# A change to a kernel

A Trainium2 kernel in raw Bass. Each change is traced through the code before it is run; then its result is given, and at the end why.

## The inputs

From the reference program:

~~~python
D_MODEL = 1024
BATCH = 1
SEQ = 256
DEPTH = 1
HEAD_DIM = 64
RWKV_HEADS = 8
RWKV_WIDTH = RWKV_HEADS * HEAD_DIM
MOBA_HEADS = 8
MOBA_WIDTH = MOBA_HEADS * HEAD_DIM
DECAY_LORA = 64
AAA_LORA = 64
GATE_LORA = 160
MOBA_BLOCK = 256
MOBA_TOPK = 3
Q_CHUNK = 64
ROT_DIM = HEAD_DIM // 4
ROPE_THETA = 500000.0
D_FF = 2816
CONV_WIDTH = 3
NORM_EPS = 1e-6
GN_EPS = 64e-5
N_BRANCH = 2
RWKV_IN = 3 * RWKV_WIDTH + DECAY_LORA + AAA_LORA + GATE_LORA
MOBA_IN = 3 * MOBA_WIDTH
GATE_IN = N_BRANCH * D_MODEL
IN_COLS = RWKV_IN + MOBA_IN + GATE_IN
DEPTH_2 = 2
CHUNK = 64
Q_BLOCK = 128
N_MIXERS = 2
N_HEADS = 16
D_ATT = N_HEADS * HEAD_DIM
SSM_GROUP = 16
D_SSM = D_MODEL
N_GROUPS = D_SSM // SSM_GROUP
STATE = 64
_FF_RAW = -(-8 * D_MODEL // 3)
D_FF_2 = -(-_FF_RAW // 256) * 256
N_FOX = (DEPTH_2 + 1) // 2
N_S5 = DEPTH_2 // 2
EPS = 1e-6
DT_MIN = 1e-3
DT_MAX = 1e-1
_drawn_inputs = setup_inputs
def setup_inputs(seed=0):
    out = dict(first_inputs(seed))
    for name, value in second_inputs(seed + 1).items():
        if name != "x":
            out[name + "_2"] = value
    return out
def setup_inputs(seed=0):
    import zlib
    import numpy as np
    out = dict(_drawn_inputs(seed))
    spreads = {}
    factors = {'w_decay_up': 5.408,
     'rwkv_ln_g': 5.681,
     'rwkv_ln_b': 4.033,
     'q_norm_g': 8.0,
     'k_norm_g': 8.0,
     'ffn_conv_b': 3.472,
     'fox_q_gain_2': 4.602,
     'fox_k_gain_2': 4.59,
     's5_lam_re_2': 8.0,
     's5_c_re_2': 2.684,
     's5_c_im_2': 2.681,
     'mix_post_gain_2': 2.981,
     'ffn_pre_gain_2': 2.71,
     'ffn_post_gain_2': 3.9}
    for name, (base, spread) in spreads.items():
        noise = np.random.default_rng([zlib.crc32(name.encode()), seed]).standard_normal(out[name].shape)
        drawn = base * np.exp(spread * noise) if base else spread * noise
        out[name] = jnp.asarray(drawn.astype(out[name].dtype))
    for name, factor in factors.items():
        out[name] = (out[name] * factor).astype(out[name].dtype)
    return out
~~~

## The kernel

This version passes the check below. Parts that the changes do not touch are left out, as marked.

~~~python
from contextlib import ExitStack
import numpy as np
import concourse.bass as bass
from concourse import mybir
ALU = mybir.AluOpType
ACT = mybir.ActivationFunctionType
F32 = mybir.dt.float32
F32R = mybir.dt.float32r
BF16 = mybir.dt.bfloat16
I32 = mybir.dt.int32
AX = mybir.AxisListType.X
P = 128
S = 256
# ... lines 14 to 55 left out
NVEC = _n
# ... lines 57 to 62 left out
NCON = _n
# ... lines 64 to 113 left out
def order_of_work():
# ... lines 115 to 145 left out
    def stream(name, nk, acts, after=None, banks=None):
# ... lines 147 to 150 left out
        def use(n, kp, j, sub, done):
# ... lines 152 to 154 left out
            emit("product", name, n, k, j, banks[j].name, acts.name, acts.k0, first, last, done,
                 both_sides(acts.tok[k])[j], banks[j].free if first else ())
# ... lines 157 to 220 left out
    def to_acts(src, ready, acts, nk, gain=None, k0=0, extra=(), kbs=None):
        for kb in kbs or range(nk // 2):
            b, p, k = bank(), new(), k0 + 2 * kb
            emit("to_acts", p, src, kb, acts.name, acts.k0 + k, gain and (gain[0], gain[1] + k), b.name, b.free,
                 [kb_of(ready[j], kb) for j in range(2)], extra)
            acts.tok[k] = acts.tok[k + 1] = ("lo_of", p, 1)
            if gain is not None:
                acts.tok[k] = ("lo_of", p, 0)
# ... lines 229 to 247 left out
    def flat(ready):
        return tuple(e for part in ready for e in part) if isinstance(ready, list) else (ready,)
# ... lines 250 to 260 left out
    def take(dst, name, j, c0, w, func, b, extra=()):
        assert norm["tok"] is not None
        emit("take", dst, name, j, c0, w, func, b.name, norm["tok"], extra)
# ... lines 264 to 292 left out
    def heads_T(src, dst, nt_, ready, gain=None, extra=(), kbs=None):
# ... lines 294 to 299 left out
        return tuple(toks)
# ... lines 301 to 352 left out
    def take_z(name, dst, w, mu0):
        tiles = [(i, min(P, w - i * P)) for i in range((w + P - 1) // P)]
        done = ()
        for kb in range(0, len(tiles), 2):
# ... lines 357 to 360 left out
            zb_free[ib] = tuple(("z", name, kb, sub) for sub in range(n))
# ... lines 362 to 461 left out
    attention("m", 8, qk_t, tuple(("take", "mv", j) for j in range(2)), fill)
# ... lines 463 to 545 left out
    def residual(stage, names, nk, acts, first, between=None):
# ... lines 547 to 549 left out
        banks = whole(stream(names[0], nk, acts))
# ... lines 551 to 554 left out
        whole(stream(names[1], nk, acts, {(0, TAIL - 1): lambda b_: add(1, 0, b_), (1, 1): lambda b_: first(),
# ... lines 556 to 562 left out
    def conv_tiles(i, n, a_dst, a_name, ca, b_dst, b_name, cb):
        held = {}
        def across(u):
            held[u] = (bank(), bank())
            for part, b, dst, name, c0 in ((0, held[u][0], a_dst, a_name, ca), (1, held[u][1], b_dst, b_name, cb)):
                b.held = True
                emit("conv_T", i, u, part, dst, name, c0, b.name, b.free)
# ... lines 570 to 608 left out
    x2_all = tuple(e for j in range(2) for c in range(2) for e in x2[j][c])
# ... lines 610 to 613 left out
    def postnorm(names, nk, acts, then=None, begun=None, beside_tail=lambda banks: None):
# ... lines 615 to 633 left out
        banks = whole(begun or stream(names[0], nk, acts))
# ... lines 635 to 638 left out
        banks = whole(stream(names[1], nk, acts, {(0, 0): beside_tail, (0, 1): biases, (0, TAIL - 1): half_way, (1, 2): lambda b_: first()}))
        take_in(1, 1, banks)
        close(1)
        gain_free[0] = tuple(("post_times", i, c, j) for c in range(2) for j in range(2))
        norm["h"] = tuple(("post", i, c, j) for c in range(2) for j in range(2))
# ... lines 644 to 671 left out
    def forget_gates():
# ... lines 673 to 678 left out
        emit("forget_mm", b.name, b.free, tuple(e for k in range(8) for e in both_sides(main.tok[k])))
# ... lines 680 to 765 left out
    fox_ready = tuple(qk_t) + (("forget_q",), ("forget_part", 2), ("chead",))
    attention("f", 16, fox_ready, tuple(("take", f"fv{c}", j) for c in range(2) for j in range(2)), step4, q_o)
# ... lines 768 to 772 left out
    x3_all = tuple(e for j in range(2) for c in range(2) for e in x3[j][c])
# ... lines 774 to 848 left out
    def drive(m_):
        bs = [bank() for _ in range(4)]
        emit("drive", m_, [b.name for b in bs], [b.free for b in bs], tuple(u_t[m_]))
# ... lines 852 to 859 left out
    def near(m_, banks):
# ... lines 861 to 881 left out
    turn(1)
    emit("s5_add", 1)
    next(g)
    turn(2)
    turn(3)
    banks = whole(g)
    for j in range(2):
        take("h", "si1", j, 512, 512, "Copy", banks[j])
    emit("s5_scan", 0)
    near(0, si_banks)
    u_t[1].extend(heads_T("h", "uT", 8, us_ready, kbs=[2, 3]))
    emit("s5_add", 2)
    emit("s5_scan", 1)
    drive(1)
    emit("s5_add", 3)
    emit("s5_states", 0)
    emit("s5_scan", 2)
    emit("s5_states", 1)
    emit("s5_scan", 3)
    emit("s5_states", 2)
    emit("s5_states", 3)
    turn(4)
    emit("s5_add", 4)
    emit("s5_far", 0, [b.name for b in y_banks[0]])
    near(1, banks)
    turn(5)
    emit("s5_add", 5)
    turn(6)
    turn(7)
    split_next()
    parts(0)
    parts(1)
    emit("s5_scan", 4)
    emit("s5_add", 6)
    emit("s5_scan", 5)
    emit("s5_add", 7)
    emit("s5_states", 4)
    split_next()
    emit("s5_scan", 6)
    emit("s5_states", 5)
    sg = [stream("sg0", 8, main, banks=si_banks)]
    next(sg[0])
    next(sg[0])
    emit("s5_scan", 7)
    emit("s5_states", 6)
    b2 = [bank() for _ in range(2)]
    for b in b2:
        b.held = True
    sg.append(stream("sg1", 8, main, banks=b2))
    next(sg[1])
    emit("s5_states", 7)
    next(sg[1])
    emit("s5_far", 1, [b.name for b in y_banks[1]])
    parts(2)
    parts(3)
    def sigmoids(c, banks):
        for j in range(2):
            emit("glu_gate", c, j, banks[j].name)
            banks[j].free = (("glu_gate", c, j),)
            banks[j].held = False
    def gated(kb):
        b = bank()
        emit("glu", kb, b.name, b.free)
        b.free = (("glu_y", kb),)
        main.tok[2 * kb] = main.tok[2 * kb + 1] = ("glu_lo", kb)
    sigmoids(0, whole(sg[0]))
    next(sg[1])
    gated(0)
    gated(1)
    sigmoids(1, whole(sg[1]))
    soon.append(lambda: (gated(2), gated(3)))
    x5, second = postnorm(["so0", "so1"], 8, main, ("ffn_pre", 8))
    x6, _ = swiglu(1, second)
    for c in range(2):
        for j in range(2):
            emit("store", c, j, x6[j][c])
    return order
class Tiles:
    pass
def place(nc, ctx):
# ... lines 962 to 980 stand in the diff
            t.bank[kind, i] = ctx.enter_context(nc.psum_tensor(f"{kind}ps{i}", [P, 512], F32))
    t.acts = {"a": (a_hi, a_lo)}
    with ExitStack() as s1:
        arena = sb("arena", [P, 101 * 256], F32, s1)
        def view(kb, n):
            at0 = int(round(kb * 256))
            return arena[:, at0:at0 + n]
        def halves(kb, n=1024):
            return view(kb, n).rearrange("p (j c) -> p j c", j=2)
        def quarters(kb, n=1024):
            return view(kb, n).rearrange("p (t s) -> p t s", t=4)
        t.yb, t.gates = halves(0), halves(4, 4096)
        t.mq, t.mk, t.mqT, t.mkT, t.mv = halves(4), halves(8), quarters(12), quarters(16), halves(20)
        t.mprob = [view(24, 384), view(25.5, 384)] + [sb(f"mprob{i}", [P, 384], F32, s1)[:, :] for i in (2, 3)]
        t.mprobT = [view(42, 384), sb("mprobT1", [P, 384], F32, s1)[:, :]]
        t.sq = view(30, 512)
        t.rt = view(32, 512).rearrange("p (a n) -> p a n", a=4)
        t.qkg = sb("qkg", [P, 4, 64], F32, s1)
        t.posi = sb("posi", [P, 2], I32, s1)
        t.rope = sb("rope", [P, 6, 2, 8], F32, s1)
        t.mrs = sb("mrs", [P, 32], F32, s1)
        t.mss = t.st[:, 8:40].rearrange("p (i j h) -> p i j h", i=2, j=2)
        t.mrr = t.mrs[:, :].rearrange("p (i j h) -> p i j h", i=2, j=2)
        t.zr, t.zk, t.zv = (quarters(52 + 4 * i) for i in range(3))
        t.lor = view(64, 768).rearrange("p (t s) -> p t s", t=3)
        t.zt = halves(67)
        t.zb = [view(kb, 514).rearrange("p (k s) -> p k s", k=2) for kb in (71, 73.25)]
        t.AR = t.h[:, :, :].rearrange("p j c -> p (j c)").rearrange("p (t c a s) -> p t c a s", t=4, c=2, a=2)
        t.btl, t.ktl = (view(kb, 1024).rearrange("p (t c s) -> p t c s", t=4, c=2) for kb in (28, 32))
        t.Vt = view(36, 1024).rearrange("p (c n) -> p c n", c=2)
        t.Bt, t.Kt = view(40, 512), view(42, 512)
        t.bon, t.gg = quarters(44), quarters(48)
        t.cs = view(76, 1032).rearrange("p (n s) -> p n s", n=8)
        t.Wp = view(80.25, 1032).rearrange("p (n s) -> p n s", n=8)
        t.Wn = view(84.5, 1024).rearrange("p (n s) -> p n s", n=8)
        t.av, t.kk, t.tm = quarters(88.5), quarters(92.5), quarters(96.5)
        t.wlora = view(36, 1024)
        t.wda, t.wgu = t.wlora[:, 0:512], t.wlora[:, 512:1024]
        t.wg2 = view(40, 512)[0:32, :]
        t.r8 = sb("r8", [8, S], F32, s1)
        t.fac = sb("fac", [P, 2, 4], F32, s1)
        t.mmx, t.mnb = sb("mmx", [P, 4, 2], F32, s1), sb("mnb", [P, 4, 2], F32, s1)
        t.msum = sb("msum", [P, 2, 8], F32, s1)
        t.wp1 = t.Wp[:, :, 1:P + 1].rearrange("p (t c) s -> p t c s", t=4)
        t.wp0 = t.Wp[:, :, 0:P].rearrange("p (t c) s -> p t c s", t=4)
        t.wn = t.Wn[:, :, :].rearrange("p (t c) s -> p t c s", t=4)
        t.Sm = view(52, 4096).rearrange("p (h a s) -> p h a s", h=8, a=4)
        t.TT = view(72, 1024).rearrange("p (h s) -> p h s", h=8)
        t.M1 = view(76, 512).rearrange("p (h s) -> p h s", h=8)
        t.Ao = [[view(kb, 512).rearrange("p (h s) -> p h s", h=4) for kb in pair] for pair in ((80, 82), (68, 70))]
        t.RU, t.U = view(84, 512), view(86, 512)
        t.S0 = view(88, 256).rearrange("p (t v) -> p t v", t=4)
# ... lines 1033 to 1039 stand in the diff
        t.aT = [sb(f"aT{i}", [P, 2, S], F32, s3) for i in range(2)]
        t.cv = [sb(f"cv{i}", [P, 2, S], F32, s3) for i in range(2)]
    t.gain = sb("gain0", [P, D])
    t.sqj = sb("sqj", [P, 512])
    with ExitStack() as s4:
        t.fq, t.fk, t.fv, t.fgt = (sb(name, [P, 2, D], F32, s4) for name in ("fq", "fk", "fv", "fgt"))
        t.wf = sb("wf", [P, 8, 16], F32, s4)
        t.wfh, t.wfl = sb("wfh", [P, 8, 8, 16], F32R, s4), sb("wfl", [P, 8, 8, 16], F32R, s4)
        t.fprob = [sb(f"fprob{i}", [P, 384], F32, s4)[:, :] for i in range(4)]
        t.fprobT = [sb(f"fprobT{i}", [P, 384], F32, s4)[:, :] for i in range(2)]
        t.fc = sb("fc", [16, 4, S], F32, s4)
        t.cqt = sb("cqt", [P, 2, 16], F32, s4)
        t.frs = sb("frs", [P, 2, 16], F32, s4)
        t.fmx, t.fnb = sb("fmx", [P, 4, 2], F32, s4), sb("fnb", [P, 4, 2], F32, s4)
        t.fgq = sb("fgq", [P, 1], F32, s4)
        t.cparts = sb("cparts", [P, S], BF16, s4)
        t.chead = sb("chead", [P, 16], BF16, s4)
        t.cone = sb("cone", [P, 16], F32, s4)
        t.fss, t.frr = sb("fss", [P, 64], F32, s4), sb("frr", [P, 64], F32, s4)
        t.fs4 = t.fss[:, :].rearrange("p (i j h) -> p i j h", i=2, j=2)
        t.fr4 = t.frr[:, :].rearrange("p (i j h) -> p i j h", i=2, j=2)
        t.fqT, t.fkT = sb("fqT", [P, 8, S], F32, s4), sb("fkT", [P, 8, S], F32, s4)
    with ExitStack() as s6:
        rot = sb("rot", [P, 4096], F32, s6)
        t.ct, t.stb = (rot[:, 2048 * i:2048 * i + 2048].rearrange("p (i j) -> p i j", i=32) for i in range(2))
        t.tmp512 = [rot[:, 512 * i:512 * i + 512] for i in range(4)]
        t.tmp1024 = [rot[:, 1024 * i:1024 * i + 1024].rearrange("p (k g) -> p k g", k=8) for i in range(4)]
        t.pr = sb("pr", [P, 16, 32], F32, s6)
        t.bt = [sb(f"bt{i}", [P, 8, 2, P], F32, s6) for i in range(4)]
        rdc = sb("rdc", [P, 1024], F32, s6)
        t.rd = [rdc[:, 512 * i:512 * i + 512] for i in range(2)]
        old = CON_AT["bones"]
        t.cc = [sb("cc0", [P, 32, 2, 16], F32, s6)] + [a.rearrange("p (i r c) -> p i r c", i=32, r=2) for a in (t.con[:, old:old + 1024], rdc[:, :])]
        t.bT = [a.rearrange("p (k r c) -> p k r c", k=2, r=2) for a in (t.con[:, old + 1024:old + 1536], t.sqj[:, :])]
        t.eye4 = t.con[:, old + 1536:old + 1568]
        t.skip = t.con[:, old + 1568:old + 1824].rearrange("p (k c) -> p k c", k=8)
        with ExitStack() as s5:
            hidden("f1", s5)
        over = sb("over", [P, 11264], F32, s6)
        t.cp = [over[:, c0:c0 + 3072].rearrange("p (i r k c) -> p i r k c", i=16, r=2, k=3) for c0 in (0, 5632)]
        t.cp3 = over[:, 3072:5120].rearrange("p (i r c) -> p i r c", i=32, r=2)
        t.near = [over[:, c0:c0 + 384].rearrange("p (k d c) -> p k d c", k=4, d=3) for c0 in (5120, 10752)]
        t.uT = over[:, 8704:10752].rearrange("p (k s) -> p k s", k=8)
    with ExitStack() as s5:
        hidden("f2", s5)
    t.sg = [t.h[:, :, 512 * i:512 * (i + 1)] for i in range(2)]
    t.src = {"x": t.x, "h": t.h, "yb": t.yb, "fq": t.fq, "fk": t.fk, "sg0": t.sg[0], "sg1": t.sg[1], "mq": t.mq, "mk": t.mk}
    t.dst = {"mq": t.mq, "mk": t.mk, "mv": t.mv, "zt": t.zt, "gates": t.gates, "at0": t.at[0], "at1": t.at[1], "sg0": t.sg[0], "sg1": t.sg[1],
             "fq": t.fq, "fk": t.fk, "fv": t.fv, "fgt": t.fgt, "h": t.h}
    t.turned = {"mqT": t.mqT, "mkT": t.mkT, "fqT": t.fqT, "fkT": t.fkT, "uT": t.uT}
    t.z = {"lor": t.lor, "zk": t.zk, "zr": t.zr, "zv": t.zv}
    return t
def vcol(t, name, i=0, rows=P):
    return t.vec[0:rows, VEC_AT[name] + i:VEC_AT[name] + i + 1]
def vcols(t, name, n):
    return t.vec[:, VEC_AT[name]:VEC_AT[name] + n]
def const(t, name, n):
    return t.con[:, CON_AT[name]:CON_AT[name] + n]
def heads(ap, n):
    return ap.rearrange("p (h d) -> p h d", h=n)
def wide(ap, n):
    return ap.unsqueeze(2).to_broadcast([ap.shape[0], ap.shape[1], n])
def by2(ap):
    return ap.rearrange("p (k s) -> p k s", k=2)
def by4(ap):
    return ap.rearrange("p (h s) -> p h s", h=4)
def over4(ap):
    return ap.unsqueeze(1).to_broadcast([P, 4, P])
def s5_unit(t, n):
    m_, q = n // 4, n % 4
    flat = t.bt[q][:, :, :, :].rearrange("p k r g -> p (k r g)")[:, 1024 * m_:1024 * m_ + 1024]
    a, b = (flat[:, 512 * i:512 * i + 512].rearrange("p (k r j) -> p k r j", k=4, r=2) for i in range(2))
    tt = slice(16 * m_ + q, 16 * m_ + q + 13, 4)
    cosines, sines = (x[:, tt, :].unsqueeze(2).to_broadcast([P, 4, 2, 64]) for x in (t.ct, t.stb))
    return a, b, flat, cosines, sines, tt
def sync_program(eng, nc, t, s, m, A, out, order):
    sp = Waiter(eng)
    do = {}
    def part(f):
        do[f.__name__] = f
        return f
    def wait_all(events):
        for e in events:
            sp.wait_ge(*m.at(*e))
    def fetch(dst, src, sem, *event):
        nc.sync.dma_start(dst, src).then_inc(m.done(sem, *event, by=16), 16)
    @part
    def ident_load():
        fetch(t.con[:, 0:P], A["ident"], s.ident, "ident")
    @part
    def vec_load():
        fetch(t.vec[:, :], A["vec"], s.con, "con")
    @part
    def x_load(c):
        cols = slice(c * 512, (c + 1) * 512)
        for j in range(2):
            fetch(t.x[:, j, cols], A["x"][j * P:(j + 1) * P, cols], s.x[c, j], "x_in", c, j)
    @part
    def tables():
        fetch(t.con[:, P:NCON], A["con"], s.tab, "con_rest")
        fetch(t.maskw[:, :], A["mask"], s.tab, "tab")
    @part
    def load(n):
        name, kp, w = SLABS[n]
        if n >= NR:
            sp.wait_ge(*m.at("slab", n - NR))
        fetch(t.raw[n % NR][:, 0:2 * w], A["w_" + name][kp], s.raw[n % NR], "raw", n)
    @part
    def moba_loads():
        fetch(t.qkg[:, :, :], A["qkg"], s.att, "gains")
        fetch(t.posi[:, :], A["posi"], s.att, "moba_in")
    @part
    def lora_loads():
        fetch(t.wlora, A["wlora"], s.lora, "wlora")
        fetch(t.wg2, A["wg2"], s.lora, "lora")
    @part
    def load_gain(i, free):
        wait_all(free)
        fetch(t.gain[:, :], A["post"][i:i + 1, :].to_broadcast([P, D]), s.gain, "post_gain", i)
    @part
    def fox_start(x2):
        wait_all(x2)
        fetch(t.wf[:, :, :], A["wf"], s.wf, "wf")
    @part
    def s5_loads(x3):
# ... lines 1165 to 1176 left out
def scalar_program(eng, nc, t, s, m, A, order):
# ... lines 1178 to 1198 left out
    def to_acts(p, src, kb, acts, k, gain, b, freed, ready, extra):
        hi = t.acts[acts][0]
# ... lines 1201 to 1205 left out
        act.wait_ge(*m.at("con"))
# ... lines 1207 to 1210 left out
    def turn_side(p, j, kb, gname, g0, b, freed, ready):
        hi = t.acts["a"][0]
# ... lines 1213 to 1218 left out
    def square_sum(r, j, waits):
        wait_all(waits)
        activate(t.h[:, j, :], t.x[:, j, :], ACT.Square, accum_out=t.st[:, j:j + 1]).then_inc(m.done(s.act_out, "square_sum", r, j), 1)
    @part
    def take(dst, name, j, c0, w, func, b, r, extra):
# ... lines 1224 to 1227 left out
        activate(t.dst[dst][:, j, c0:c0 + w], t.bank[b][:, 0:w], f, scale=t.st[:, 2 + j:3 + j]).then_inc(m.done(s.act_out, "take", name, j), 1)
# ... lines 1229 to 1361 left out
    def y_scale(kb, b, freed):
        act.wait_ge(*m.at("y", kb))
        act.wait_ge(*m.at("grp", "g3", 1))
        activate(t.acts["a"][0][:, 4 + 2 * kb:6 + 2 * kb, :], t.Y[:, 2 * kb:2 * kb + 2, :], ACT.Copy).then_inc(m.done(s.act_out, "y_hi", kb), 1)
# ... lines 1366 to 1375 left out
    def conv_hi(i, u):
        k = 4 * i + 2 * u
        act.wait_ge(*m.at("conv_gate", i, u))
        activate(t.acts["f0"][0][:, k:k + 2, :], t.cv[u][:, :, :], ACT.Copy).then_inc(m.done(s.act_out, "conv_hi", i, u), 1)
    last_square = []
    @part
    def post_square(i, name, c, j, b):
# ... lines 1383 to 1385 left out
        activate(t.sqj[:, :], t.bank[b][:, :], ACT.Square, accum_out=t.st[:, 40 + 2 * j + c:41 + 2 * j + c]).then_inc(
# ... lines 1387 to 1389 left out
    def root_table(i):
        act.wait_ge(*m.at("eps", 3))
        activate(t.st[:, 54:55], t.eps[:, 0:1], ACT.Sqrt, bias=t.eps[:, 0:1], scale=1.0).then_inc(m.done(s.act_out, "root_table", i), 1)
    @part
    def post_root(i, j):
        act.wait_ge(*m.at("post_square", i, 1, j))
        act.wait_ge(*m.at("post_bias", i, j))
        activate(t.st[:, 48 + j:49 + j], t.st[:, 41 + 2 * j:42 + 2 * j], ACT.Sqrt, bias=t.st[:, 50 + j:51 + j], scale=1.0 / D).then_inc(
# ... lines 1398 to 1424 left out
    def s5_columns(i, x3):
        if i == 0:
            act.wait_ge(*m.at("con"))
# ... lines 1428 to 1457 left out
    def c_spread(k):
        act.wait_ge(*m.at("c_power", k))
        act.wait_ge(*m.at("slab", SLABS.index(("0dn1", 5, 512))))
        for g in range(2):
            rows, cols = slice(64 * g, 64 * g + 64), slice(16 * g, 16 * g + 16)
            for m_ in range(2):
                activate(t.cp[m_][rows, :, :, k, cols], t.cc[k][rows, 16 * m_:16 * m_ + 16, :, :], ACT.Copy).then_inc(
# ... lines 1465 to 1472 left out
    def k_table(m_, b):
        act.wait_ge(*m.at("k_skip", m_))
        activate(t.near[m_][:, :, 1:3, :], by4(t.bank[b][:, :])[:, :, 32:96].rearrange("p k (d c) -> p k d c", d=2), ACT.Copy).then_inc(
# ... lines 1476 to 1485 left out
    def s5_parts(kb, b):
# ... lines 1487 to 1491 left out
        activate(t.acts["a"][0][:, 2 * kb:2 * kb + 2, :], y2, ACT.Copy).then_inc(m.done(s.act_out, "s5_hi", kb), 1)
# ... lines 1493 to 1497 left out
    def glu(kb, b, freed):
        act.wait_ge(*m.at("glu_y", kb))
        activate(t.acts["a"][0][:, 2 * kb:2 * kb + 2, :], t.uT[:, 2 * kb:2 * kb + 2, :], ACT.Copy).then_inc(m.done(s.act_out, "glu_hi", kb), 1)
# ... lines 1501 to 1503 left out
def vector_program(eng, nc, t, s, m, order):
# ... lines 1505 to 1540 left out
    def to_acts(p, src, kb, acts, k, gain, b, freed, ready, extra):
        hi, lo = t.acts[acts]
# ... lines 1543 to 1552 left out
    def turn_side(p, j, kb, gname, g0, b, freed, ready):
        hi, lo = t.acts["a"]
# ... lines 1555 to 1560 left out
    def root(r):
        for j in range(2):
            dve.wait_ge(*m.at("square_sum", r, j))
        rsqrt(t.st[:, 2:4], t.st[:, 0:2], 2, 1.0 / D, 1e-6, "root", r)
# ... lines 1565 to 1598 left out
    def head_roots(kind, i):
        dve.wait_ge(*m.at("head_sums", kind, i, 0 if kind == "m" else 1, 1))
        if kind == "m":
            rsqrt(t.mrs[:, 16 * i:16 * i + 16], t.st[:, 8 + 16 * i:24 + 16 * i], 16, 1.0 / 64, 1e-6, "head_roots", "m", i)
# ... lines 1603 to 1727 left out
    def pair_scores(c, i, banks, freed):
# ... lines 1729 to 1735 left out
        for u in range(2):
            d = t.Sm[:, 2 * i + u].rearrange("p (w a) s -> p w (a s)", w=2)
            dve.wait_ge(*m.at("pair", c, i, u))
# ... lines 1739 to 1807 left out
    def y_low(kb):
        hi, lo = t.acts["a"]
# ... lines 1810 to 1847 left out
    def conv_lo(i, u):
        hi, lo = t.acts["f0"]
# ... lines 1850 to 1861 left out
    def post_bias(i, j):
        dve.wait_ge(*m.at("post_square", i, 0, j))
        V.tensor_scalar(t.st[:, 50 + j:51 + j], t.st[:, 40 + 2 * j:41 + 2 * j], 1.0 / D, 1e-6, ALU.mult, ALU.add).then_inc(
            m.done(s.dve_out, "post_bias", i, j), 1)
    @part
    def post_root(i, j):
        a, xh, y, tt = (t.st[:, c + j:c + j + 1] for c in (44, 52, 48, 56))
        dve.wait_ge(*m.at("post_square", i, 1, j))
        V.tensor_tensor(a, t.st[:, 40 + 2 * j:41 + 2 * j], t.st[:, 41 + 2 * j:42 + 2 * j], ALU.add).then_inc(m.done(s.dve_out, "post_sum", i, j), 1)
# ... lines 1871 to 1877 left out
        V.scalar_tensor_tensor(t.st[:, 46 + j:47 + j], tt, 1.5, y, ALU.add, ALU.mult).then_inc(m.done(s.dve_out, "post_root", i, j), 1)
    @part
    def post_add(i, c, j):
# ... lines 1881 to 1883 left out
        V.scalar_tensor_tensor(xs, hs, t.st[:, 46 + j:47 + j], xs, ALU.mult, ALU.add).then_inc(m.done(s.dve_out, "post", i, c, j), 1)
    @part
    def gate_up(dst, name, up, j, c0, w, b):
# ... lines 1887 to 1889 left out
        V.scalar_tensor_tensor(d, t.bank[b][:, c0:c0 + w], t.st[:, 2 + j:3 + j], d, ALU.mult, ALU.mult).then_inc(
# ... lines 1891 to 2038 left out
    def c_power3():
# ... lines 2040 to 2050 left out
        for g in range(2):
            rows, cols = slice(64 * g, 64 * g + 64), slice(16 * g, 16 * g + 16)
            V.tensor_tensor(t.cp3[rows, :, 0, cols], re[rows], by_im[rows], ALU.add).then_inc(m.done(s.dve_out, "c3_re", g), 1)
            V.tensor_tensor(t.cp3[rows, :, 1, cols], im[rows], by_re[rows], ALU.subtract).then_inc(
# ... lines 2055 to 2074 left out
    def k_table(m_, b):
        dve.wait_ge(*m.at("k_build", 2 * m_ + 1))
        dve.wait_ge(*m.at("skip_weights"))
        V.tensor_tensor(t.near[m_][:, :, 0, :], by4(t.bank[b][:, :])[:, :, 0:32], t.skip[:, 4 * m_:4 * m_ + 4, :], ALU.add).then_inc(
# ... lines 2079 to 2105 left out
    def s5_parts(kb, b):
        hi, lo = t.acts["a"]
# ... lines 2108 to 2111 left out
    def glu(kb, b, freed):
        hi, lo = t.acts["a"]
# ... lines 2114 to 2122 left out
def gpsimd_program(eng, nc, t, s, m, order):
# ... lines 2124 to 2221 left out
    def fox_start(x2):
        wait_all(x2)
        G.memset(t.cparts[:, :], 0.0).then_inc(m.done(s.pool_out, "cparts0"), 1)
        G.tensor_tensor(t.cone[:, :], t.con[:, 0:16], t.con[:, 32:48], ALU.add).then_inc(m.done(s.pool_out, "cone"), 1)
        pool.wait_ge(*m.at("cone"))
        G.tensor_tensor(t.chead[:, :], t.cone[:, :], t.con[:, 64:80], ALU.add).then_inc(m.done(s.pool_out, "chead"), 1)
    @part
    def c_zero():
        pool.wait_ge(*m.at("slab", SLABS.index(("0dn1", 5, 512))))
        for m_ in range(2):
            for g in range(2):
                rows, cols = slice(64 * g, 64 * g + 64), slice(16 - 16 * g, 32 - 16 * g)
                pool.wait_ge(*m.last(s.pool_out))
                G.memset(t.cp[m_][rows, :, :, :, cols].rearrange("p i r k c -> p (i r k) c"), 0.0).then_inc(m.done(s.pool_out, "c_zero", m_, g), 1)
        pool.wait_ge(*m.at("c_zero", 1, 1))
    @part
    def c_power3():
        pool.wait_ge(*m.at("grp", "0dn1", 1))
        for g in range(2):
            rows, cols = slice(64 * g, 64 * g + 64), slice(16 - 16 * g, 32 - 16 * g)
            pool.wait_ge(*m.last(s.pool_out))
            G.memset(t.cp3[rows, :, :, cols], 0.0).then_inc(m.done(s.pool_out, "c3_zero", g), 1)
# ... lines 2244 to 2250 left out
    def s5_angle(g, i):
        c, st = t.ct[:, 8 * g:8 * g + 8, :], t.stb[:, 8 * g:8 * g + 8, :]
        if i == 0:
            pool.wait_ge(*m.at("b_power", 0))
            G.tensor_tensor(st, wide(t.pr[:, 13, 8 * g:8 * g + 8], 64), const(t, "iota", 64).unsqueeze(1).to_broadcast([P, 8, 64]),
                            ALU.mult).then_inc(m.done(s.pool_out, "angle", g), 1)
        elif i == 1:
            pool.wait_ge(*m.at("angle_round", g))
            G.tensor_tensor(st, st, c, ALU.subtract).then_inc(m.done(s.pool_out, "angle_rest", g), 1)
    @part
    def s5_skip():
        i4 = [t.con[:, 32 * q:32 * q + 32] for q in range(4)]
# ... lines 2263 to 2283 left out
def tensor_program(eng, nc, t, s, m, order):
# ... lines 2285 to 2293 left out
    def turn(o, i, n=P):
        return T.transpose(o, i, t.con[0:n, 0:n])
    @part
    def product(name, n, k, j, b, acts, k0, first, last, done, ready, freed):
        w, sub = SLABS[n][2], k % 2
        wh, wl = (a[:, sub * w:(sub + 1) * w] for a in (t.whi[n % NH], t.wlo[n % NR]))
        xh, xl = (a[:, k0 + k, j * P:(j + 1) * P] for a in t.acts[acts])
# ... lines 2301 to 2322 left out
    def to_acts(p, src, kb, acts, k, gain, b, freed, ready, extra):
# ... lines 2324 to 2452 left out
    def pair_scores(c, i, banks, freed):
        pe.wait_ge(*m.at("ar", 3))
        pe.wait_ge(*m.at("ktl", 3))
        for n_, keys in enumerate((t.btl, t.ktl)):
            for u in range(2):
# ... lines 2458 to 2461 left out
                if n_:
                    mm.then_inc(m.done(s.pe_side, "pair", c, i, u), 1)
# ... lines 2464 to 2594 left out
    def conv_T(i, u, which, dst, name, c0, b, freed):
        wait_all(freed)
        for sub in range(2):
            for j in range(2):
                k = c0 + (2 * u + sub) * P
# ... lines 2600 to 2603 left out
    def forget_mm(b, freed, ready):
# ... lines 2605 to 2607 left out
        o, (ah, al) = t.bank[b][:, 0:S], t.acts["a"]
# ... lines 2609 to 2615 left out
    def forget_row(b, r):
        pe.wait_ge(*m.at("root", r))
        for j in range(2):
            mm = T.matmul(t.bank[b][0:16, S + j * P:S + (j + 1) * P], t.st[:, 2 + j:3 + j].to_broadcast([P, 16]), t.con[:, 0:P], start=True, stop=True)
# ... lines 2620 to 2628 left out
    def a_rows(i, b, freed):
# ... lines 2630 to 2632 left out
        for kt in (2 * i, 2 * i + 1):
            for r in range(2):
                for q in range(4):
                    tile = 4 * kt + q
                    mm = T.matmul(t.bank[b][32 * q:32 * q + 32, 256 * (kt % 2) + P * r:256 * (kt % 2) + P * r + P],
                                  t.pr[:, 4 + r, tile:tile + 1].to_broadcast([P, 32]), t.con[:, 0:P], start=True, stop=True, tile_position=(0, 32 * q))
# ... lines 2639 to 2648 left out
    def k_build(p, b, freed):
# ... lines 2650 to 2653 left out
        for k in range(2):
            kt = 2 * p + k
            for r in range(2):
                for q in range(4):
                    mm = T.matmul(t.bank[b][32 * q:32 * q + 32, P * (kt % 4):P * (kt % 4) + 96], t.bT[p % 2][:, k, r, 32 * q:32 * q + 32],
                                  t.cp[kt // 4][:, 4 * (kt % 4) + q, r, :, :], start=(r == 0), stop=(r == 1), tile_position=(0, 32 * q))
# ... lines 2660 to 2675 left out
    def y_part(banks, kt, c0, n):
        at0 = 256 * (kt % 2) + c0
        return t.bank[banks[kt % 4 // 2]], slice(at0, at0 + n)
    @part
    def s5_near(m_, banks, freed):
# ... lines 2681 to 2683 left out
        for kt in range(4 * m_, 4 * m_ + 4):
            for lag in range(4):
                w, c0, u0, n = (t.near[m_][:, kt % 4, lag, :], 64 * lag, 0, 192 - 64 * lag) if lag < 3 else (t.skip[:, kt, :], 192, 192, 64)
                b, cols = y_part(banks, kt, c0, n)
# ... lines 2688 to 2691 left out
    def s5_far(m_, banks):
# ... lines 2693 to 2696 left out
        for kt in range(4 * m_, 4 * m_ + 4):
            for step in range(4):
                n = 64 if step == 3 else 63
                b, cols = y_part(banks, kt, 64 * step + 64 - n, n)
                for r in range(2):
                    for q in range(4):
                        c = t.cp3[:, 4 * kt + q, r, :] if step == 2 else t.cp[m_][:, 4 * (kt % 4) + q, r, (1, 2, 0, 0)[step], :]
# ... lines 2704 to 2718 left out
class Signals:
    def __init__(self, make):
        self.pe_sums, self.pe_side = make("pe_sums"), make("pe_side")
        self.act_hi, self.act_out = make("act_hi"), make("act_out")
# ... lines 2723 to 2727 left out
        self.con, self.tab, self.att, self.lora = (make(n + "_in") for n in ("con", "tab", "att", "lora"))
# ... lines 2729 to 2759 left out
def constants():
    t = np.arange(P)
    con = np.zeros((P, NCON), np.float32)
    def put(name, a):
        con[:, CON_AT[name]:CON_AT[name] + a.shape[1]] = a
# ... lines 2765 to 2782 left out
    return con, (words.view(np.uint32) >> 16).astype(np.uint16).view(np.int16)
def arrays_of(inputs):
    I = {k: np.asarray(v) for k, v in inputs.items()}
    out = {"x": np.ascontiguousarray(I["x"][0])}
    con, out["mask"] = constants()
    out["ident"], out["con"] = con[:, 0:P], con[:, P:]
# ... lines 2789 to 2802 left out
    out["vec"] = np.concatenate([cols(parts[n], k) for n, k in VEC_TILES], 1)
    rows = lambda a: np.broadcast_to(a.reshape(1, -1), (P, a.size))
    out["qkg"] = np.stack([rows(I["q_norm_g"]), rows(I["k_norm_g"]), rows(I["q_norm_g"]), rows(I["k_norm_g"])], 1)
# ... lines 2806 to 2811 left out
    out["post"] = np.stack([mp[0], fp[0], mp[1], fp[1]])
# ... lines 2813 to 2871 left out
~~~

## The check

Each version is built for the chip and then run in the instruction-level simulator with its race detector on. The run must end, and the outputs must be finite and agree with the reference within bounds. A version can fail by a data race, a semaphore race, a deadlock, NaN or inf, wrong values, a read of memory that it has not written, or a refusal by the build. The simulator fills memory that was never written with NaN and refuses most reads of bytes that still belong to an earlier tile. The race detector takes semaphore waits and drains, with what follows from them, as order. Queue order serves between TensorE's matmuls and transposes, except in the row-tile case below; on another engine it does not order a compute instruction's write after an earlier compute instruction's read, whatever the distance. It also counts as data races, when nothing orders them, two engines on one PSUM bank and 32-partition quadrant, reads included; two matmuls from different row tiles of one tiling mode into one bank and quadrant; and two Pool instructions in which different Q7 cores both read or both write the same 16 partitions, the cores being counted from each operand's start partition. A wait on an engine's compute instruction covers its earlier compute instructions. Most reads of SBUF or PSUM bytes last written under another tensor's name are refused, padding included.

## Change 1, to the kernel above

~~~diff
--- before.py
+++ after.py
@@ -962,19 +962,22 @@
     t = Tiles()
     def sb(name, shape, dt=F32, stack=ctx):
         return stack.enter_context(nc.sbuf_tensor(name, shape, dt))
+    t.st = sb("st", [P, 64])
+    t.vec = sb("vec", [P, NVEC])
     with ExitStack() as s0:
         t.raw = [sb(f"raw{i}", [P, 1024], F32, s0) for i in range(NR)]
     t.wlo = [sb(f"wlo{i}", [P, 1024], F32R) for i in range(NR)]
     t.whi = [sb(f"whi{i}", [P, 1024], F32R) for i in range(NH)]
     t.x = sb("x", [P, 2, D])
     t.h = sb("h", [P, 2, D])
-    a_hi, a_lo = sb("a_hi", [P, 8, S], F32R), sb("a_lo", [P, 8, S], F32R)
-    t.vec, t.con = sb("vec", [P, NVEC]), sb("con", [P, NCON])
+    pair = sb("a_pair", [P, 8, S, 2], F32R)
+    a_hi, a_lo = (pair[:, :, :, i] for i in range(2))
+    t.con = sb("con", [P, NCON])
     t.maskw = sb("maskw", [P, 3 * P], mybir.dt.int16)
     t.maskb = t.maskw[:, :].bitcast(BF16).rearrange("p (a s) -> p a s", a=3)
     t.eps = sb("eps", [P, 4])
-    t.st = sb("st", [P, 64])
     t.nt = sb("nt", [P, 4, 64])
+    sb("to_a_multiple_of_512", [P, 16])
     t.bank = {}
     for kind in "wt":
         for i in range(4):
@@ -1033,7 +1036,8 @@
         t.Y, t.Y2 = quarters(89), quarters(93)
         t.ua = [view(52 + 2 * i, 512) for i in range(4)]
     def hidden(name, stack):
-        t.acts[name] = (sb(name + "_hi", [P, 22, S], F32R, stack), sb(name + "_lo", [P, 22, S], F32R, stack))
+        pair = sb(name + "_pair", [P, 22, S, 2], F32R, stack)
+        t.acts[name] = tuple(pair[:, :, :, i] for i in range(2))
     with ExitStack() as s3:
         hidden("f0", s3)
         t.at = [sb(f"at{i}", [P, 2, 512], F32, s3) for i in range(2)]
~~~

### Trace

1. The diff, hunk by hunk.
 - Hunk 1: `st` and `vec` are allocated before `raw`. `a_hi` and `a_lo` become stride-2 views of one `a_pair` [P, 8, 256, 2] F32R. `con` is now allocated alone, and a 64-byte pad follows `nt`.
 - Hunk 2: `hidden` makes one `name_pair` [P, 22, 256, 2] F32R, with hi as index 0 and lo as index 1. It serves f0, f1 and f2. No semaphore, wait or PSUM bank is edited.

2. Does moving `st` and `vec` break the sharing of `raw` with `wlo`? `raw` is released at the end of `s0`, and `wlo`, of the same count and size, is taken next. Both now start after `st` and `vec`, so slot i still shares bytes with slot i. The pad is neither read nor written. Its 64 bytes are the only growth, because a pair holds exactly the bytes of the two tensors it replaces. This closes.

3. Are the views usable where tensors stood? `product` takes `a[:, k0 + k, j * P:(j + 1) * P]`, a [128, 128] operand with element step 2 and partition step one row. `to_acts`-type writes such as `t.acts["a"][0][:, 2 * kb:2 * kb + 2, :]` have steps 512 and 2. Partitions still come from dim 0, and each start is a multiple of 4 bytes, as the Trainium skill's SBUF page requires. The wider stride can cost speed. The Trainium skill does not forbid a step of 2 for a matmul operand. Hi and lo writers touch alternate words, never the same word.

4. Who else owns the bytes of the hidden pairs? `hidden("f1", s5)` is allocated inside `s6` and released. `over = sb("over", [P, 11264], F32, s6)` follows at once, with 22 × 256 × 2 = 11264 floats, so `over` covers f1 float for float. Its views are:
 - cp[0]: 0 to 3072
 - cp3: 3072 to 5120
 - near[0]: 5120 to 5504
 - cp[1]: 5632 to 8704
 - uT: 8704 to 10752
 - near[1]: 10752 to 11136

5. In the old layout, hi tile k sat at 256k and lo tile k at 5632 + 256k. Tiles 0 to 11 therefore covered 0 to 3072 and 5632 to 8704, exactly cp[0] and cp[1]. In the new layout tile k, both halves, sits at 512k to 512k + 512:
 - first trip: k=0 at 0 to 512
 - middle: k=11 at 5632 to 6144, and k=12 at 6144 to 6656
 - last: k=21 at 10752 to 11264
 cp[1] now covers tiles 11 to 16.

6. Which wait guards cp? In `c_zero`: `pool.wait_ge(*m.at("slab", SLABS.index(("0dn1", 5, 512))))`. The scalar `c_spread` has the same wait. `load` waits on `m.at("slab", n - NR)` before refilling a raw slot, so that event marks a slab as consumed. Slab 5 carries k = 10 and 11 (`sub = k % 2`). The wait therefore covers reads of tiles 0 to 11 only; slabs 6 to 10 (k 12 to 21) remain. The tie of f1 to "0dn1" is in omitted `swiglu` lines, but the split at 12 tiles and the overlay match it.

7. Does another wait delay cp[1]? `c_zero` prints whole: slab 5, then `m.last(s.pool_out)`, its own engine's count. `c_power3`, by contrast, waits `m.at("grp", "0dn1", 1)`, the end of the whole group, before touching cp3. That was needed for old hi tiles 12 to 19. cp does not have that wait. Earlier Pool waits and the place in the order lie in omitted lines; no printed line adds one.

8. Concrete collision: for `m_` = 1, g = 0, `G.memset(t.cp[m_][rows, ...cols])` clears rows 0 to 63, columns 16 to 31 of each 32-float group. At i = 3 it starts at 5632 + 576 + 16 = 6224, inside tile 12. TensorE reads tile 12, hi and lo, in slab 6's products, for which no semaphore was waited on. `c_spread` for `m_` = 1 writes the complementary columns under the same wait. Pool or ACT writes and TensorE reads of these bytes are unordered.

9. cp[0] now covers tiles 0 to 5, already consumed, so it closes. cp3 keeps its group wait and closes. The releases of f0 and f2 rest partly on omitted lines.

10. Weighing: the overlay of cp[1] on tiles 12 to 16 lacks order independently of timing. A memset that lands early would also make TensorE read foreign bytes or wrong values, but the missing order is the more direct fault. The forecast is a data race between the cp[1] writes and the remaining 0dn1 products.

Verdict before the run: it fails with a data race (chance of passing: 5 in 100).

### Result

The version failed with a data race.

~~~text
RaceCondition: Single-core race (core 0)
WRITE(over) without proper synchronization with prior op READ(f1_pair) which is PE instruction #4101, but this WRITE is only synchronized with PE instructions through #4098.
Prior Instruction I-9841 :  PE Matmult out=[dt.float32@wps0_set+511:[[512, 128], [-1, 512]]] in=[dt.float32r@wlo3_set+511:[[1024, 128], [-1, 512]], dt.float32r@f1_pair_set+6144:[[11264, 128], [2, 128]]] start_tensor_calc=False stop_tensor_calc=False tile_size=(128, 128) tile_position=(0, 0) 
Current Instruction I-2046 : ACT Activation out=[dt.float32@over_set+5632:[[11264, 64], [96, 32], [1, 16]]] in=[dt.float32@cc0_set+512:[[1024, 64], [1, 512]], 0, 1, 0] func=ActivationFunctionType.Copy  update:S[act_out]++1
~~~

## Trying a fix

Steps 6 to 8 found it: the ACT write at `over_set+5632` is `c_spread`, the PE #4101 read at `f1_pair_set+6144` is tile 12, unordered past #4098. Repair: both `cp` views must fit tiles 0 to 11, floats 0 to 6144; moving views avoids later waits that might deadlock.

~~~diff
--- before.py
+++ after.py
@@ -1081,7 +1081,7 @@
             hidden("f1", s5)
         over = sb("over", [P, 11264], F32, s6)
-        t.cp = [over[:, c0:c0 + 3072].rearrange("p (i r k c) -> p i r k c", i=16, r=2, k=3) for c0 in (0, 5632)]
-        t.cp3 = over[:, 3072:5120].rearrange("p (i r c) -> p i r c", i=32, r=2)
-        t.near = [over[:, c0:c0 + 384].rearrange("p (k d c) -> p k d c", k=4, d=3) for c0 in (5120, 10752)]
+        t.cp = [over[:, c0:c0 + 3072].rearrange("p (i r k c) -> p i r k c", i=16, r=2, k=3) for c0 in (0, 3072)]
+        t.cp3 = over[:, 6144:8192].rearrange("p (i r c) -> p i r c", i=32, r=2)
+        t.near = [over[:, c0:c0 + 384].rearrange("p (k d c) -> p k d c", k=4, d=3) for c0 in (8192, 10752)]
         t.uT = over[:, 8704:10752].rearrange("p (k s) -> p k s", k=8)
     with ExitStack() as s5:
~~~

`cp` now ends at 6144, where tile 12 begins, so the slab 5 wait covers it. `cp3` takes 6144 to 8192 behind its group wait, and `near[0]` ends at 8576, below `uT` at 8704; no views overlap and no space is added. The old `near[0]` lay on hi tiles 20 and 21, so its order likely covers tile 16. The remaining risk is a hidden race at the f2 overlay or in left-out lines, which seems small. Chance of passing: 89 in 100.

The patched version passed the check.

The pass confirms that `c_zero` and `c_spread` may keep the slab 5 wait once both `cp` views lie below 6144; the patched version was not run on a chip. The patch cures the fault, adds no wait and keeps the interleaved pairs. The moves of `cp3` and `near[0]` were not tested alone, and that `near[0]` is ordered after tile 16 rested on left-out lines. A later slab wait before the `cp[1]` writes is untried and might deadlock.

## Why change 1 failed

The deciding rule, from the code and the message, is that a wait covers PE work only up to its event. Before the change, `cp` lay on exactly hi and lo of tiles 0 to 11, which the slab 5 wait covers. The Trainium skill's architecture page says that engines run independently and that unsynced access to the same memory is a real hazard, so a chip could multiply overwritten activations.

The trace in hindsight. Steps 5 to 8 decided it, and they hold: the tile arithmetic, the slab 5 wait and the collision in tile 12.

Step 8 led with the Pool memset; the simulator named the ACT write, which the same step put under the same wait. Step 6's tie of f1 to "0dn1" rested on left-out `swiglu` lines; the message fits it but does not name the group. Step 7's doubt about a further wait is settled for ACT. The Pool race is likely, but no message names it. Step 9 left f0 and f2 to omitted lines; the patched version passes with both interleaved.

To carry over. When the layout of a buffer changes and another tensor later overlays its bytes, recompute which tiles each overlay view now covers, and compare them with the tiles that the overlay writer's waits, with what follows from them, prove consumed.
